# A change to a kernel

A Trainium2 kernel in raw Bass. Each change is traced through the code before it is run; then its result is given, and at the end why.

## The inputs

From the reference program:

~~~python
D_MODEL = 1024
BATCH = 1
SEQ = 1024
DEPTH = 1
M_WIDTH = D_MODEL // 2
M_HEADS = 4
M_HEAD_DIM = M_WIDTH // M_HEADS
M_CHUNK = 64
M_CONV = 4
N_WIDTH = D_MODEL - M_WIDTH
N_HEADS = 8
N_KV_GROUPS = 2
N_HEAD_DIM = N_WIDTH // N_HEADS
KV_WIDTH = N_KV_GROUPS * N_HEAD_DIM
CMP_BLOCK = 32
CMP_STRIDE = 16
CMP_HIDDEN = 2 * N_HEAD_DIM
SLC_BLOCK = 64
SLC_TOPK = 16
WINDOW = 512
NSA_Q_BLOCK = 32
ROPE_THETA = 10000.0
MOE_GROUPS = 4
EXPERTS_PER_GROUP = 8
N_EXPERTS = MOE_GROUPS * EXPERTS_PER_GROUP
TOP_K_IN_GROUP = 2
EXPERT_FF = D_MODEL // 2
MOE_ROW_BLOCK = 128
RMS_EPS = 1e-6
IN_WIDTHS = (M_WIDTH, M_WIDTH, M_WIDTH, M_WIDTH, M_HEADS, M_HEADS, N_WIDTH, KV_WIDTH, KV_WIDTH, KV_WIDTH, KV_WIDTH, KV_WIDTH, KV_WIDTH, 3 * N_HEADS)
IN_WIDTH = sum(IN_WIDTHS)
kernel_name = 'hybrid_mlstm_nsa_hmoe_block'
~~~

The reference program's inputs, by name, type and shape:

~~~text
x: float32 [1, 1024, 1024]
c: float32 [1, 1024]
positions: int32 [1, 1024]
ada_w: float32 [1, 1024, 6144]
ada_b: float32 [1, 6144]
norm_mix_pre: float32 [1, 1024]
norm_mix_post: float32 [1, 1024]
norm_ffn_pre: float32 [1, 1024]
norm_ffn_post: float32 [1, 1024]
w_in: float32 [1, 1024, 3360]
mlstm_conv_w: float32 [1, 4, 1024]
mlstm_gate_b: float32 [1, 8]
mlstm_head_norm: float32 [1, 512]
cmp_pe_k: float32 [1, 32, 64]
cmp_w1_k: float32 [1, 2048, 128]
cmp_w2_k: float32 [1, 128, 64]
cmp_pe_v: float32 [1, 32, 64]
cmp_w1_v: float32 [1, 2048, 128]
cmp_w2_v: float32 [1, 128, 64]
w_out: float32 [1, 1024, 1024]
router_grp_w: float32 [1, 1024, 4]
router_grp_b: float32 [1, 4]
router_exp_w: float32 [1, 1024, 32]
router_exp_b: float32 [1, 32]
expert_w1: float32 [1, 32, 1024, 512]
expert_w3: float32 [1, 32, 1024, 512]
expert_w2: float32 [1, 32, 512, 1024]
~~~

## The kernel

This version passes the check below. Parts that the changes do not touch are left out, as marked.

~~~python
from contextlib import ExitStack
import numpy as np
import concourse.bass as bass
from concourse import mybir
F32 = mybir.dt.float32
I32 = mybir.dt.int32
BF16 = mybir.dt.bfloat16
ALU = mybir.AluOpType
ACT = mybir.ActivationFunctionType
AX = mybir.AxisListType
P = 128
S = D = 1024
NT = S // P
KT = D // P
CH = S // 512
HD = 64
# ... lines 17 to 22 left out
NE = 32
# ... lines 24 to 28 left out
COS, SIN = 8192, 9216
CONV = 10240
MKT = 12294
# ... lines 32 to 34 left out
QT = RING0 + 8192
KSL, KWN, KCT = QT + 4096, QT + 5120, QT + 6144
VV = QT + 8224
MQT = VV + 2048
YM = MQT + 4096
SMALL = YM + 4096
WORDS = 53200
MH_SCALE = float(np.float32(P ** -0.5))
TWO_PI = 2 * np.pi
PI2_MID = float(np.round((TWO_PI - 6.28125) * 2 ** 21) / 2 ** 21)
PI2 = (6.28125, PI2_MID, TWO_PI - 6.28125 - PI2_MID)
# ... lines 46 to 53 stand in the diff
TWICE = ORDER.index(3)
assert ORDER[TWICE + 1] == NE
CAP_STEPS = (7, 14, 27)
# ... lines 57 to 61 left out
STEP_ROWS = [rows_of(place) for place in ORDER]
# ... lines 63 to 65 left out
    first, last = [], []
# ... lines 67 to 85 left out
OVER_FILLS = [[16 * fills[j] for j in slots] for slots in OVER_SLOT]
# ... lines 87 to 92 stand in the diff
    jobs += [("tok", t) for t in range(NT)] + [("kwn", c) for c in range(CH)] + ["gT"]
    for j in range(4):
        jobs += [("q", j, c) for c in range(CH)] + [("ada", 4)] * (j == 2)
    jobs += ["gcol", ("ada", 5)] + [(n, c) for n in ("kc", "ksl", "vc") for c in range(CH)] + [("ada", 6)]
    for j in range(4):
        jobs += [("mq", j, c) for c in range(CH)] + [("ada", 6 + j)] * (j > 0)
    for j in range(4):
        jobs += [("mk", j, c) for c in range(CH)] + [("ada", 10 + j)] * (j < 2)
    jobs += [("chid", 0), ("chid", 1), "kcmp", "vcmp"]
    jobs += [("mv", t) for t in range(NT)]
    jobs += [("S", 0), ("kr", 0)]
    for c in range(NT):
# ... lines 105 to 117 stand in the diff
    w_out = d["w_out"].rearrange("(k p) n -> p k n", p=P)
# ... lines 119 to 133 left out
IT_KWN, IT_NQ, IT_KC, IT_MQ, IT_MK, IT_MV, IT_MO = 4, 6, 7, 10, 12, 16, 19
# ... lines 135 to 141 stand in the diff
            return ctx.enter_context(nc.semaphore(name))
        arena = ctx.enter_context(nc.sbuf_tensor("arena", [P, WORDS], F32))
        ps = ctx.enter_context(nc.psum_tensor("ps", [P, 8, 512], F32))
        def view(at, *shape, parts=P):
            n = int(np.prod(shape))
            v = arena[0:parts, at:at + n]
            if len(shape) == 2:
                v = v.rearrange("p (a b) -> p a b", b=shape[1])
            if len(shape) == 3:
                v = v.rearrange("p (a b c) -> p a b c", b=shape[1], c=shape[2])
            return v
        small = [SMALL]
        def tiny(*shape, parts=P, dt=F32):
            at = small[0]
            small[0] += int(np.prod(shape))
            assert small[0] <= WORDS
            v = view(at, *shape, parts=parts)
            return v if dt is F32 else v.bitcast(dt)
# ... lines 160 to 164 left out
        ring = [view(RING0, KT, 512), view(RING0 + 4096, KT, 512), view(RING2, KT, 512)]
# ... lines 166 to 170 left out
        xn = view(XN, NT, D)
# ... lines 172 to 192 left out
        ident_b = tiny(P // 2).bitcast(BF16)
# ... lines 194 to 197 left out
        mod = tiny(48)
        scale1, shift1, scale2, shift2 = (tiny(KT) for _ in range(4))
# ... lines 200 to 216 left out
        eps_col = tiny(1)
# ... lines 218 to 232 left out
        d_old = nc.dram_tensor("d_old", (32, 1), F32).ap()
# ... lines 234 to 240 stand in the diff
        silu_c, ada_summed = sem("silu_c"), sem("ada_summed")
# ... lines 242 to 262 left out
        probs_T = [[view(MKT + 5120 + 512 * (2 * i + g), 512) for g in range(2)] for i in range(2)]
        out_T = [view(MKT + 7168 + 512 * k, 512) for k in range(2)]
# ... lines 265 to 277 stand in the diff
        iota_b, iota128 = view(MKT + 10604, NB), view(MKT + 10476, P)
        iota32, iota8, iota4 = view(MKT + 10388, NE), view(MKT + 10420, 8), view(MKT + 10428, 4)
        iota8m, iota4m = view(MKT + 10432, 8), view(MKT + 10440, 4)
        iota_o = view(MKT + 10340, NOV)
        tile_no = view(MKT + 10460, 2 * NT)
        key_bias, pos_id = view(MKT + 10664, NE), view(MKT + 10700, 1)
        lane_hot = view(RING0, NT * P).bitcast(BF16).rearrange("p (n l) -> p n l", l=P)
# ... lines 285 to 292 stand in the diff
        row_f64, row_f32 = tiny(CAP_STEPS[2] - CAP_STEPS[0]), tiny(NE - CAP_STEPS[2] + CAP_STEPS[1] - CAP_STEPS[0])
# ... lines 294 to 309 left out
        rank, slot, far = (route(NT, NE) for _ in range(3))
# ... lines 311 to 315 left out
        key, place, shrink, cap, excess, over, over_inc, base, jump, ones32, own = (route(NE) for _ in range(11))
# ... lines 317 to 345 left out
        d_x2 = nc.dram_tensor("d_x2", (S, D), F32).ap()
        scale_f, shift_f = view(QT + 8192, KT), view(QT + 8200, KT)
        d_mod = nc.dram_tensor("d_mod", (4, D), F32).ap()
        d_xn = nc.dram_tensor("d_xn", (2 * S, D), F32).ap()
        d_y = nc.dram_tensor("d_y", (2 * S, D), F32).ap()
        scores_ready, row_max, probs_ready = sem("scores_ready"), sem("row_max"), sem("probs_ready")
        turn_done, turned_read = [[sem(f"{n}{g}") for g in range(2)] for n in ("turn_done", "turned_read")]
        pv_done, out_copied, heads_done = sem("pv_done"), sem("out_copied"), sem("heads_done")
# ... lines 354 to 361 stand in the diff
        x2_stored, x2_in = [sem(f"x2_stored{i}") for i in range(2)], [sem(f"x2_in{t}") for t in range(NT)]
# ... lines 363 to 370 left out
        mod_hop = sem("mod_hop")
# ... lines 372 to 378 stand in the diff
            return [0] if kind == "c" else list(range(max(0, t - 4) if kind == "w" else 0, t + 1))
# ... lines 380 to 444 left out
        def evacuate_turned(eng, copy, e, g):
            q = TURN[e[1:]]
            eng.wait_ge(turn_done[g], TURNED_AT[(e[1:], g)])
            if q >= 2:
                eng.wait_ge(pv_done, q - 1)
            copy(probs_T[q % 2][g], ps[:, 4 + g, :]).then_inc(turned_read[g], 1)
        def turned_at(k, rows):
# ... lines 452 to 470 stand in the diff
            ring_slot.append(slot_)
            ring_total[slot_] += 16 * len(pieces)
            ring_want.append(ring_total[slot_])
        def end_stage(eng, k):
            eng.drain().then_inc(stage_end[k], 1)
            eng.wait_ge(stage_end[k], 4)
        def chain(eng, step):
            count = [0]
            def link(ins):
                count[0] += 1
                ins.then_inc(step, 1)
                eng.wait_ge(step, count[0])
# ... lines 483 to 488 left out
        def _(sp):
            rows = [(0, "ada_b"), (48, "norm_mix_pre"), (56, "norm_mix_post"), (64, "norm_ffn_pre"),
                    (72, "norm_ffn_post"), (80, "c"), (88, "mlstm_head_norm")]
            for at_row, name in rows:
                src = d[name].rearrange("(r p) -> r p", p=P)
                sp.dma_start(vec[at_row:at_row + src.shape[0], :], src).then_inc(vec_in, 16)
            sp.dma_start(vec[92:124, :], d["mlstm_conv_w"].rearrange("j (r p) -> (j r) p", p=P)).then_inc(vec_in, 16)
            def load_ring(i):
                was, j = ring_before[i], ring_slot[i]
                if was in ada_of and ada_of[was] < 4:
                    sp.wait_ge(psum_ready, JOB[("adam", ada_of[was])] + 1)
                elif was in ada_of:
                    sp.wait_ge(ada_summed, ada_of[was] - 3)
                elif was is not None:
                    sp.wait_ge(psum_ready, JOB[last_job[was]] + 1)
                for col, part, src in ITEMS[i][1]:
                    if i == IT_CMP:
                        dst = view(RING2 + col, 16, P)
                    else:
                        dst = ring[j][:, :, col:col + src.shape[2]]
# ... lines 509 to 515 stand in the diff
                for a, n in enumerate("kv"):
                    src = d["cmp_pe_" + n].rearrange("(j o) d -> o d j", o=2)
                    for o in range(2):
                        sp.dma_start(pairs_kv[a][o * HD:(o + 1) * HD, S:S + 16], src[o]).then_inc(const_in, 16)
            sp.dma_start(w2c[:, 0, :], d["cmp_w2_k"]).then_inc(const_in, 16)
            sp.dma_start(w2c[:, 1, :], d["cmp_w2_v"]).then_inc(const_in, 16)
            sp.dma_start(gate_b, d["mlstm_gate_b"].broadcast_to([P, 8])).then_inc(const_in, 16)
            sp.dma_start(freq, d["rope_cols"]).then_inc(const_in, 16)
            sp.dma_start(pos_i, d["positions"].broadcast_to([P, S])).then_inc(const_in, 16)
            for i in range(5, IT_WOUT):
                load_ring(i)
            sp.wait_ge(psum_ready, JOB[("chid", 1)] + 1)
# ... lines 528 to 530 left out
            sp.dma_start(a_old, d_old.rearrange("r a -> a r").broadcast_to([P, 32])).then_inc(decay_in, 16)
# ... lines 532 to 548 left out
            def load_weight(j, n, e):
                src = d[f"expert_w{n}"][bass.ds(e, 1)]
                if n == 2:
                    sp.dma_start(w_down[j], src.rearrange("a (k p) n -> p (a k) n", p=P)).then_inc(w_in[j], 16)
                else:
                    sp.dma_start(w_up[j], src.rearrange("a (p k) n -> p (a k) n", p=P)).then_inc(w_in[j], 16)
            def load_static(v):
                n, q = LOADS[v]
                load_weight(SLOT_OF[LOADS[v]], n, PINNED[ORDER[q]])
# ... lines 558 to 566 left out
            for i, row in enumerate((gm_row, gf_row)):
# ... lines 568 to 596 stand in the diff
                n, q = LOADS[v]
                place = ORDER[q]
                e = sp.value_load(expert_at[place:place + 1, 0:1], min_val=0, max_val=NE - 1)
# ... lines 600 to 619 left out
            def load_residual(t):
                sp.dma_start(x2_back[t], d_x2[t * P:(t + 1) * P, :]).then_inc(x2_in[t], 16)
# ... lines 622 to 626 left out
            sp.wait_ge(y_stored[(NQ + 1) % 2], 16 * (sp_blocks // 2) + STORES[NQ + 1] - 8 * NE)
# ... lines 628 to 634 stand in the diff
                sp.wait_ge(g_done, t + 1)
# ... lines 636 to 638 left out
        def _(pool):
# ... lines 640 to 670 left out
            pool.wait_ge(psum_ready, JOB[("mv", NT - 1)] + 1)
# ... lines 672 to 678 left out
            nc.gpsimd.affine_select(out=mask_w[:, 0:P], in_=mask_w[:, 0:P], compare_op=ALU.is_gt, fill=NEG, base=0,
# ... lines 680 to 686 stand in the diff
            for v_, n_, b_ in ((iota32, NE, 0), (iota8, 8, 0), (iota4, 4, 0), (iota8m, 8, -64), (iota4m, 4, -64),
# ... lines 688 to 694 left out
            for n in range(2):
                pool.wait_ge(ring_in[n], ring_want[IT_WOUT + n])
# ... lines 697 to 703 stand in the diff
            def gather_rows(q):
                rows, place = STEP_ROWS[q], ORDER[q]
# ... lines 706 to 710 left out
            def scatter_rows(q):
                rows, place, y = STEP_ROWS[q], ORDER[q], yo[q % 2]
                pool.wait_ge(yo_ready, q + 1)
                for width in parts_of(rows):
                    if width == P:
                        to, at_, y = d_y, row_tok[:, place:place + 1], yo[q % 2]
                    elif width == 64:
                        to, y = d_y.rearrange("r (a n) -> (r a) n", a=2), yo[q % 2][:, 0:512]
                        at_ = row_64[:, place - CAP_STEPS[0]:place - CAP_STEPS[0] + 1]
                    else:
                        to, y = d_y.rearrange("r (a n) -> (r a) n", a=4), yo[q % 2][:, 512:768]
                        j = place - CAP_STEPS[0] if rows == 96 else place - CAP_STEPS[2] + CAP_STEPS[1] - CAP_STEPS[0]
                        at_ = row_32[:, j:j + 1]
# ... lines 724 to 755 left out
        def _(act):
            link = chain(act, act_step)
            was_read(act, "vec")
            nc.scalar.activation(sc_rep, cols[:, 80:88].unsqueeze(2).broadcast_to([P, KT, 32]), ACT.Silu).then_inc(silu_c, 1)
# ... lines 760 to 766 stand in the diff
                                         accum_out=sum_sq[:, t:t + 1]).then_inc(sq_done, 1)
                act.wait_ge(norm_ms, c + 1)
                nc.scalar.activation(rstd[:, 4 * c:4 * c + 4], rstd[:, 4 * c:4 * c + 4], ACT.Sqrt).then_inc(norm_sqrt, 1)
# ... lines 770 to 776 left out
            for k in ON_ACT:
                for c in range(CH):
                    was_read(act, ("hT", c, k))
                nc.scalar.activation(hT[:, k, :], hT[:, k, :], ACT.Identity, scale=scale1[:, k:k + 1],
                                     bias=mod[:, k:k + 1]).then_inc(hT_act, 1)
# ... lines 782 to 884 left out
            for c in range(NT):
# ... lines 886 to 905 left out
                nc.scalar.activation(rs4[:, c % 2, :], ssq4[:, c % 2, :], ACT.Sqrt, scale=1.0 / P,
                                     bias=eps_col).then_inc(h_sqrt, 1)
            act.drain().then_inc(stage_end["C"], 1)
            for e in EVENTS:
                if e[0] == "scores":
# ... lines 911 to 917 left out
                    else:
                        n = key_count(t, kind)
                        for g in range(2):
                            act.wait_ge(row_max, u + g + 1)
                            p_ = probs[kind][g][h][:, 0:n]
                            nc.scalar.activation(p_, p_, ACT.Exp, scale=-1.0, bias=nmax[:, (u + g) % 8:(u + g) % 8 + 1],
                                                 accum_out=sums[:, t % 2, "csw".index(kind), 2 * h + g:2 * h + g + 1])\
# ... lines 925 to 927 left out
                if e[0] == "out_copy":
# ... lines 929 to 932 left out
                    nc.scalar.copy(out_T["sw".index(kind)], ps[:, 6, :]).then_inc(out_copied, 1)
# ... lines 934 to 970 stand in the diff
# ... lines 971 to 998 left out
            for j, t in enumerate(BY_PRODUCT):
                for k in range(2):
# ... lines 1001 to 1007 stand in the diff
                    act.wait_ge(g_summed, t // 2 + 1)
                    j = BY_PRODUCT.index(t)
                    return ps[:, 2 * j:2 * j + 2, :].rearrange("p a b -> p (a b)")
# ... lines 1011 to 1013 left out
            for t in range(NT):
# ... lines 1015 to 1018 left out
                nc.scalar.activation(junk_g, sum_of(t), ACT.Square, accum_out=sum_g[:, t % 2:t % 2 + 1]).then_inc(g_sq, 1)
                act.wait_ge(g_sq, t + 1)
                nc.scalar.activation(rs_g[:, t % 2:t % 2 + 1], sum_g[:, t % 2:t % 2 + 1], ACT.Sqrt, scale=1.0 / D,
                                     bias=eps_col).then_inc(g_sqrt, 1)
        @block.tensor
        def _(pe):
            def last_of(ins):
                ins.then_inc(psum_ready, 1)
# ... lines 1027 to 1269 left out
            def e_turn(t):
                for n, y in enumerate((ym, yn)):
                    b = claim(pe, ("yT", t, n))
                    for k in range(4):
                        last = nc.tensor.transpose(b[:, P * k:P * k + P], y[:, t, P * k:P * k + P], ident)
                    last_of(last)
# ... lines 1276 to 1282 stand in the diff
            def e_logits(t):
                b = claim(pe, ("lg", t))
                for k in range(KT):
                    if k % 4 == 0:
                        was_read(pe, ("xT2", t, k // 4))
                    last = nc.tensor.matmul(b[:, 0:36], h2T[:, k, :], w_router[:, k, :], start=(k == 0), stop=(k == KT - 1))
                last_of(last)
            def e_shift():
                pe.wait_ge(const_in, 208)
                pe.wait_ge(router_scaled, 2)
                b = claim(pe, "shift")
# ... lines 1294 to 1323 stand in the diff
            nc.tensor.matmul(b[:, 0:256], lower, hv, start=True, stop=True)
            last_of(nc.tensor.matmul(b[:, 256:512], ones_b, hv, start=True, stop=True))
# ... lines 1326 to 1426 left out
                    over_block(i, s)
# ... lines 1428 to 1434 stand in the diff
                                                start=(k == 0), stop=(k == 1))
                last.then_inc(g_summed, 1)
        @block.vector
        def _(dve):
# ... lines 1439 to 1654 left out
            for n_event, e in enumerate(EVENTS):
# ... lines 1656 to 1690 left out
                if e[0] == "out_turn":
# ... lines 1692 to 1700 left out
                    for k in (1, 0):
                        V.tensor_tensor(scaled[k], ps[:, 4 + k, :].rearrange("p (a n) -> p a n", n=HD),
                                        rsum[:, 1 + k, :].unsqueeze(2).broadcast_to([P, 8, HD]), ALU.mult).then_inc(outs_read[k], 1)
# ... lines 1704 to 1716 left out
            for edge in (64.0, 96.0):
# ... lines 1718 to 1773 stand in the diff
                return v.unsqueeze(2).broadcast_to([P, NT, n])
            def first_hot(onehot, index, values, best, eq, scratch, n, io, iom):
# ... lines 1776 to 1787 left out
            V.tensor_tensor(e2, m2, m1, ALU.subtract).then_inc(exp_args, 1)
# ... lines 1789 to 1859 left out
            read(V.tensor_tensor(row_tok, b[:, NB:2 * NB], tile_part, ALU.add), "table")
# ... lines 1861 to 1970 left out
~~~

## The check

Each version is built for the chip and then run in the instruction-level simulator with its race detector on. The run must end, and the outputs must be finite and agree with the reference within bounds. A version can fail by a data race, a semaphore race, a deadlock, NaN or inf, wrong values, a read of memory that it has not written, or a refusal by the build. The simulator fills memory that was never written with NaN and refuses most reads of bytes that still belong to an earlier tile.

## Change 1, to the kernel above

~~~diff
--- before.py
+++ after.py
@@ -46,8 +46,14 @@
 PI_IN = 3.1415925
 ROUND = 1.5 * 2 ** 23
 XN = MQT
-SLOT = [0, 4096, 8192, QT, QT + 4096, MQT, YM, MKT, MKT + 4096, MKT + 8192]
+SLOT = [0, QT, QT + 4096, MQT, YM, 4096, 8192, MKT, MKT + 4096, MKT + 8192]
 NS = 10
+PAIRS = NT // 2
+BY_NORM = [t for i in range(PAIRS) for t in (2 * i + 1, 2 * i)]
+NTH = {t: n for n, t in enumerate(BY_NORM)}
+PRODUCTS = (1, 6, 7, 5, 2, 4, 3)
+def product_at(i, m):
+    return 7 * i + PRODUCTS.index(m) + 1
 PINNED = (0, 16, 31)
 ORDER = [0, 27, 1, 28, 2, 29, 14, 7, 30, 15, 8, 16, 3, 32, 17, 9, 18, 19, 4, 10, 20, 21, 5, 11, 22, 23, 12, 6, 24, 25, 13, 26, 31]
 NQ = len(ORDER)
@@ -87,6 +93,10 @@
 STORES = [0, 0]
 for rows in STEP_ROWS:
     STORES.append(STORES[-2] + 16 * len(parts_of(rows)))
+TURN_BANKS = (1, 2, 3)
+P_BANK = {6: 6, 4: 6, 7: 7, 5: 0, 3: 0}
+def product_bank(i, m):
+    return P_BANK[m] if m in P_BANK else 4 + i % 2
 def job_list():
     jobs = ["vec"] + [("hT", 0, k) for k in range(KT)] + [("adam", 0)] + [("hT", 1, k) for k in range(4)]
     jobs += [("adam", 1)] + [("hT", 1, k) for k in range(4, KT)] + [("adam", 2), ("adam", 3), "ada03"]
@@ -105,13 +115,20 @@
         jobs += [("mo", c)]
         jobs += [("S", c + 1)] * (c + 1 < NT) + [("kr", c + 1)] * (c + 2 < NT) + [("num", c, p) for p in range(2)]
         jobs += [("kv", c, p) for p in range(2) if c + 1 < NT] + [("int", c, p) for p in range(2)]
-    jobs += [("yT", 0, 0), ("yT", 0, 1)]
-    for t in range(NT):
-        before = [("xT2", t - 1, 0), ("xT2", t - 1, 1)] if t else []
-        jobs += [("yT", t + 1, n) for n in range(2) if t + 1 < NT]
-        jobs += [("out", t, 0)] + before + [("out", t, 1)] + [("lg", t - 1) if t else "shift"]
-    jobs += [("xT2", NT - 1, 0), ("xT2", NT - 1, 1), ("lg", NT - 1), "rank", "table"]
-    return {n: i for i, n in enumerate(jobs)}
+    n_before = len(jobs)
+    jobs += [("yT", t, n) for t in range(2) for n in range(2)] + ["shift"]
+    for i in range(PAIRS + 1):
+        for t in (2 * i - 1, 2 * i - 2) if i else ():
+            jobs += [("xT2", t, 0), ("xT2", t, 1), ("lg", t)]
+        if i + 1 < PAIRS:
+            jobs += [("yT", t, n) for t in (2 * i + 2, 2 * i + 3) for n in range(2)]
+    jobs += ["rank", "table"]
+    place, used = {}, [0] * 8
+    for i, n in enumerate(jobs):
+        b = i % 8 if i < n_before else TURN_BANKS[(i - n_before) % len(TURN_BANKS)]
+        place[n] = (b, used[b])
+        used[b] += 1
+    return {n: i for i, n in enumerate(jobs)}, place
 def ring_items(d):
     w_in = d["w_in"].rearrange("(k p) n -> p k n", p=P)
     ada = d["ada_w"].rearrange("(k p) n -> p k n", p=P)
@@ -135,7 +152,7 @@
 IT_ADA = {0: 0, 1: 1, 2: 2, 3: 3, 4: 5, 5: 8, 6: 9, 7: 11, 8: 13, 9: 14, 10: 15, 11: 17}
 IT_CMP, IT_WOUT = 18, 20
 def build(nc, d, out):
-    JOB = job_list()
+    JOB, PLACE = job_list()
     ITEMS = ring_items(d)
     with ExitStack() as ctx:
         def sem(name):
@@ -234,7 +251,7 @@
         psum_ready = sem("psum_ready")
         bank_read = [sem(f"bank_read{i}") for i in range(8)]
         ring_in = [sem(f"ring_in{i}") for i in range(3)]
-        vec_in, x_in, const_in = sem("vec_in"), [sem(f"x_in{t}") for t in range(NT)], sem("const_in")
+        vec_in, tile_in, const_in = sem("vec_in"), [sem(f"tile_in{t}") for t in range(NT)], sem("const_in")
         pool_const, masks_in = sem("pool_const"), sem("masks_in")
         sq_done, norm_ms, norm_sqrt, xn_done = sem("sq_done"), sem("norm_ms"), sem("norm_sqrt"), sem("xn_done")
         mod_ready = sem("mod_ready")
@@ -265,13 +282,18 @@
         scaled = [view(KCT + 512 + 512 * k, 8, HD) for k in range(2)]
         mask_s, mask_w = view(10240, S), view(10240 + S, 640)
         ones_sq = view(MKT + 9472, P)
-        lower, ones_b = (view(MKT + 9600 + 64 * i, P // 2).bitcast(BF16) for i in range(2))
+        lower, ones_b = view(MKT + 12238, P // 2).bitcast(BF16), ident_b
         E0 = MKT
         xt = [view(E0 + D * i, D) for i in range(2)]
-        yT = [view(E0 + D * (2 + i), KT, P) for i in range(2)]
-        y_row, junk_e = view(E0 + 4 * D, D), view(E0 + 5 * D, D)
-        xn2 = [view(E0 + D * (6 + i), D) for i in range(2)]
-        h2T = view(E0 + 8 * D, KT, P)
+        yT = [view(E0 + D * (2 + i), KT, P) for i in range(4)]
+        y_row = [view(E0 + D * (6 + i), D) for i in range(2)]
+        xn2 = [view(6656, D), view(E0 + 8704, D)]
+        h2T = view(5632, KT, P)
+        junk_e = view(7680, 512)
+        s1, s2, s4 = (view(4096 + 512 * i, 4, P) for i in range(3))
+        t1 = [view(COS + 512 * k, 512) for k in range(4)]
+        t2 = [view(at_, 512) for at_ in (E0 + 8192, MKT + 10702, MKT + 11214, MKT + 11726)]
+        t4 = [view(10240 + 512 * k, 512) for k in range(4)]
         logits = view(MKT + 9728, NT, 36)
         w_router = view(MKT + 10016, KT, 36)
         b_router = view(MKT + 10304, 36)
@@ -285,8 +307,8 @@
         tok_hot = view(RING0 + 2 * NT * P, 2 * NT * NB).bitcast(BF16).rearrange("p (n a b) -> p n a b", a=2, b=NB)
         pair_cmp = view(RING0, NE, NE)
         gm_row, gf_row = view(VV, D), view(VV + D, D)
-        ys, y_base, rs_y, xs_, rs_x = tiny(2), tiny(1), tiny(1), tiny(1), tiny(2)
-        w_shift = view(E0 + 7 * D, KT, 36)
+        ys, y_base, rs_y, xs_, rs_x = tiny(2, 2), tiny(2), tiny(2), tiny(2), tiny(2)
+        w_shift = view(6656, KT, 36)
         gates2 = tiny(2, NT)
         row_tok = tiny(NB, dt=I32)
         row_f = tiny(NB)
@@ -354,8 +376,10 @@
         out_turned, outs_read = sem("out_turned"), [sem(f"outs_read{k}") for k in range(2)]
         wout_scaled, xt_in = sem("wout_scaled"), [sem(f"xt_in{i}") for i in range(2)]
         rows_in, router_scaled, x2_half = sem("rows_in"), sem("router_scaled"), sem("x2_half")
-        y_sq, y_sqrt, x2_done = sem("y_sq"), sem("y_sqrt"), sem("x2_done")
-        x_sq, x_sqrt, xn2_done = sem("x_sq"), sem("x_sqrt"), sem("xn2_done")
+        y_sqrt, x2_done = sem("y_sqrt"), sem("x2_done")
+        x_sqrt, xn2_done = sem("x_sqrt"), sem("xn2_done")
+        p_done, p1_out, u_done, c_done = sem("p_done"), sem("p1_out"), sem("u_done"), sem("c_done")
+        s_ready, t_ready, t4_ready = sem("s_ready"), sem("t_ready"), sem("t4_ready")
         xn_stored = [sem(f"xn_stored{i}") for i in range(2)]
         exp_args, exps_done, hots_ready, slots_hot, toks_hot = sem("exp_args"), sem("exps_done"), sem("hots_ready"), sem("slots_hot"), sem("toks_hot")
         w_in = [sem(f"w_in{j}") for j in range(NS)]
@@ -372,7 +396,6 @@
         stage_f = sem("stage_f")
         idx_seen, store_seen = sem("idx_seen"), sem("store_seen")
         row_f_ready, parts_in, parts_ready = sem("row_f_ready"), sem("parts_in"), sem("parts_ready")
-        y_in = [sem(f"y_in{i}") for i in range(NT)]
         g_scaled, g_added, g_sq, g_sqrt, g_done = (sem(n) for n in ("g_scaled", "g_added", "g_sq", "g_sqrt", "g_done"))
         out_stored, g_normed, g_summed, gate_diag = sem("out_stored"), sem("g_normed"), sem("g_summed"), sem("gate_diag")
         def key_blocks(t, kind):
@@ -452,19 +475,19 @@
             per = 4 if rows > 64 else 8
             return ps[:, k // per, rows * (k % per):rows * (k % per) + rows]
         def bank(name):
-            return ps[:, JOB[name] % 8, :]
+            return ps[:, PLACE[name][0], :]
         def claim(eng, name):
-            j = JOB[name]
-            if j >= 8:
-                eng.wait_ge(bank_read[j % 8], j // 8)
+            b, n = PLACE[name]
+            if n:
+                eng.wait_ge(bank_read[b], n)
             return bank(name)
         def ready(eng, name):
             eng.wait_ge(psum_ready, JOB[name] + 1)
             return bank(name)
         def read(ins, name):
-            ins.then_inc(bank_read[JOB[name] % 8], 1)
+            ins.then_inc(bank_read[PLACE[name][0]], 1)
         def was_read(eng, name):
-            eng.wait_ge(bank_read[JOB[name] % 8], JOB[name] // 8 + 1)
+            eng.wait_ge(bank_read[PLACE[name][0]], PLACE[name][1] + 1)
         ring_total, ring_want, ring_slot, ring_before = [0, 0, 0], [], [], []
         for i, (slot_, pieces) in enumerate(ITEMS):
             ring_before.append(max([n for n in range(i) if ring_slot[n] == slot_], default=None))
@@ -509,7 +532,7 @@
                     with nc.allow_non_contiguous_dma(reason="gate weights are 8 and 24 columns"):
                         sp.dma_start(dst, src).then_inc(ring_in[j], 16)
             for t in range(NT):
-                sp.dma_start(xn[:, t, :], d["x"][t * P:(t + 1) * P, :]).then_inc(x_in[t], 16)
+                sp.dma_start(xn[:, t, :], d["x"][t * P:(t + 1) * P, :]).then_inc(tile_in[t], 16)
             for i in range(5):
                 load_ring(i)
             with nc.allow_non_contiguous_dma(reason="small gate weights and columns, once"):
@@ -568,29 +591,37 @@
                 sp.dma_start(row, d_mod[2 + i:3 + i, :].broadcast_to([P, D])).then_inc(rows_in, 16)
             for t in range(2):
                 sp.dma_start(xt[t], d["x"][t * P:(t + 1) * P, :]).then_inc(xt_in[t], 16)
-            for v in range(5):
+            for v in range(3):
                 load_static(v)
-            for t in range(NT):
-                sp.wait_ge(x2_done, t + 1)
-                sp.dma_start(d_x2[t * P:(t + 1) * P, :], xt[t % 2]).then_inc(x2_stored[t % 2], 16)
-                sp.wait_ge(xn2_done, t + 1)
-                sp.dma_start(d_xn.rearrange("(k s) n -> s k n", k=2)[t * P:(t + 1) * P],
-                             xn2[t % 2].unsqueeze(1).broadcast_to([P, 2, D])).then_inc(xn_stored[t % 2], 16)
-                if t + 2 < NT:
-                    sp.wait_ge(x2_stored[t % 2], 16 * (t // 2) + 16)
+            for i in range(PAIRS):
+                tiles = (2 * i + 1, 2 * i)
+                for t in tiles:
+                    sp.wait_ge(x2_done, NTH[t] + 1)
+                    sp.dma_start(d_x2[t * P:(t + 1) * P, :], xt[t % 2]).then_inc(x2_stored[t % 2], 16)
+                if i == PAIRS - 1:
+                    sp.wait_ge(p_done, 7 * PAIRS)
+                    load_static(6)
+                for t in tiles:
+                    sp.wait_ge(xn2_done, NTH[t] + 1)
+                    sp.dma_start(d_xn.rearrange("(k s) n -> s k n", k=2)[t * P:(t + 1) * P],
+                                 xn2[t % 2].unsqueeze(1).broadcast_to([P, 2, D])).then_inc(xn_stored[t % 2], 16)
+                for t in tiles if i + 1 < PAIRS else ():
+                    sp.wait_ge(x2_stored[t % 2], 16 * i + 16)
                     sp.wait_ge(psum_ready, JOB[("xT2", t, 1)] + 1)
                     sp.dma_start(xt[t % 2], d["x"][(t + 2) * P:(t + 3) * P, :]).then_inc(xt_in[t % 2], 16)
-                if t == NT - 2:
+                if i == PAIRS - 2:
                     sp.wait_ge(psum_ready, JOB[("yT", NT - 1, 1)] + 1)
-                    load_static(5)
-                    load_static(6)
-            sp.wait_ge(psum_ready, JOB[("xT2", NT - 1, 1)] + 1)
+                    load_static(3)
+                    load_static(4)
             for s in range(2):
-                sp.wait_ge(x2_stored[s], 16 * NT // 2)
+                sp.wait_ge(x2_stored[s], 16 * PAIRS)
+            load_static(8)
+            sp.wait_ge(psum_ready, JOB[("xT2", 2 * PAIRS - 2, 1)] + 1)
             load_static(7)
+            sp.wait_ge(psum_ready, JOB[("lg", 2 * PAIRS - 2)] + 1)
             for s in range(2):
-                sp.wait_ge(xn_stored[s], 16 * NT // 2)
-            load_static(8)
+                sp.wait_ge(xn_stored[s], 16 * PAIRS)
+            load_static(5)
             sp.wait_ge(stage_end["E"], 4)
             sp.wait_ge(table_ready, 1)
             for v in range(NS - 1, len(LOADS)):
@@ -628,7 +659,7 @@
             sp.sem_inc(store_seen, 1)
             for t in range(NT):
                 for k, y in enumerate((y1, y2)):
-                    sp.dma_start(y[t], d_y[(k * NT + t) * P:(k * NT + t + 1) * P, :]).then_inc(y_in[t], 16)
+                    sp.dma_start(y[t], d_y[(k * NT + t) * P:(k * NT + t + 1) * P, :]).then_inc(tile_in[t], 16)
                 if t >= 2:
                     load_residual(t)
             for t in range(NT):
@@ -680,7 +711,6 @@
                                     pattern=[[1, P]], channel_multiplier=-1).then_inc(masks_in, 1)
             end_stage(pool, "C")
             link(nc.gpsimd.memset(ones_sq, 1.0))
-            link(nc.gpsimd.memset(ones_b, 1.0))
             link(nc.gpsimd.memset(lower, 0.0))
             link(nc.gpsimd.affine_select(out=lower, in_=lower, compare_op=ALU.is_gt, fill=-1.0, base=0,
                                          pattern=[[1, P]], channel_multiplier=-1))
@@ -697,7 +727,20 @@
                 for k in range(4):
                     w = ring[n][:, k, :]
                     nc.gpsimd.tensor_scalar(w, w, cols[:, 88 + k:89 + k], None, ALU.mult).then_inc(wout_scaled, 1)
+            pool.wait_ge(wout_scaled, 8)
+            for k in range(4):
+                nc.gpsimd.tensor_tensor(t1[k], ring[1][:, k, :], ring[0][:, k, :], ALU.subtract).then_inc(t_ready, 1)
+            for k in range(4):
+                pool.wait_ge(t_ready, k + 1)
+                nc.gpsimd.tensor_tensor(t2[k], ring[1][:, 4 + k, :], t1[k], ALU.subtract).then_inc(t_ready, 1)
+            for k in range(4):
+                w = ring[1][:, k, :]
+                nc.gpsimd.tensor_tensor(w, ring[1][:, 4 + k, :], w, ALU.subtract).then_inc(t_ready, 1)
             end_stage(pool, "D")
+            link(nc.gpsimd.memset(ones_b, 1.0))
+            for k in range(4):
+                pool.wait_ge(t_ready, 4 + k + 1)
+                nc.gpsimd.tensor_tensor(t4[k], ring[0][:, 4 + k, :], t2[k], ALU.subtract).then_inc(t4_ready, 1)
             for s in range(2):
                 pool.wait_ge(xn_stored[s], 16 * NT // 2)
             end_stage(pool, "E")
@@ -760,7 +803,7 @@
             nc.scalar.activation(sc_col, cols[:, 80:88], ACT.Silu).then_inc(silu_c, 1)
             for c in range(CH):
                 for t in range(4 * c, 4 * c + 4):
-                    act.wait_ge(x_in[t], 16)
+                    act.wait_ge(tile_in[t], 16)
                     if t >= 2:
                         act.wait_ge(sq_done, t - 1)
                     nc.scalar.activation(junk[:, t % 2, :], xn[:, t, :], ACT.Square,
@@ -934,37 +977,60 @@
             act.drain().then_inc(stage_end["D"], 1)
             def e_turned(t):
                 b = ready(act, ("yT", t, 0))
-                if t >= 2:
-                    act.wait_ge(psum_ready, JOB[("out", t - 2, 1)] + 1)
-                read(nc.scalar.copy(yT[t % 2][:, 0:4, :], b.rearrange("p (k n) -> p k n", n=P)), ("yT", t, 0))
+                if t >= 4:
+                    act.wait_ge(p_done, 7 * (t // 2 - 1))
+                read(nc.scalar.copy(yT[t % 4][:, 0:4, :], b.rearrange("p (k n) -> p k n", n=P)), ("yT", t, 0))
             def e_router(t):
                 b = ready(act, ("xT2", t, 0))
-                if t >= 1:
-                    act.wait_ge(psum_ready, JOB[("lg", t - 1)] + 1)
+                if NTH[t]:
+                    act.wait_ge(psum_ready, JOB[("lg", BY_NORM[NTH[t] - 1])] + 1)
                 last = nc.scalar.copy(h2T[:, 0:4, :], b.rearrange("p (k n) -> p k n", n=P))
                 read(last, ("xT2", t, 0))
+            def keep_first(i):
+                act.wait_ge(p_done, product_at(i, 1))
+                if i:
+                    act.wait_ge(x2_done, 2 * i)
+                nc.scalar.copy(y_row[0][:, 512:1024], ps[:, product_bank(i, 1), :]).then_inc(p1_out, 1)
+            def square(src, t, n):
+                link(nc.scalar.activation(junk_e, src, ACT.Square, accum_out=ys[:, t % 2, n:n + 1]))
+            def row_norm(t, n):
+                o = t % 2
+                link(nc.scalar.activation(y_base[:, o:o + 1], ys[:, o, 1 - n:2 - n], ACT.Identity, scale=1.0 / D, bias=eps_col))
+                nc.scalar.activation(rs_y[:, o:o + 1], ys[:, o, n:n + 1], ACT.Sqrt, scale=1.0 / D,
+                                     bias=y_base[:, o:o + 1]).then_inc(y_sqrt, 1)
+            def square_x(t):
+                act.wait_ge(x2_done, NTH[t] + 1)
+                if t >= 2:
+                    act.wait_ge(x_sqrt, NTH[t] - 1)
+                    act.wait_ge(xn_stored[t % 2], 16 * (t // 2))
+                link(nc.scalar.activation(xn2[t % 2], xt[t % 2], ACT.Square, accum_out=xs_[:, t % 2:t % 2 + 1]))
+                nc.scalar.activation(rs_x[:, t % 2:t % 2 + 1], xs_[:, t % 2:t % 2 + 1], ACT.Sqrt, scale=1.0 / D, bias=eps_col).then_inc(x_sqrt, 1)
             e_turned(0)
-            for t in range(NT):
-                if t + 1 < NT:
-                    e_turned(t + 1)
-                if t:
-                    act.wait_ge(x2_done, t)
-                    act.wait_ge(x_sq, t)
-                for n in range(2):
-                    b = ready(act, ("out", t, n))
-                    nc.scalar.activation(junk_e[:, 512 * n:512 * n + 512], b, ACT.Square, accum_out=ys[:, n:n + 1]).then_inc(y_sq, 1)
-                    act.wait_ge(y_sq, 2 * t + n + 1)
-                    if n == 0:
-                        link(nc.scalar.activation(y_base, ys[:, 0:1], ACT.Identity, scale=1.0 / D, bias=eps_col))
-                        if t:
-                            e_router(t - 1)
-                nc.scalar.activation(rs_y, ys[:, 1:2], ACT.Sqrt, scale=1.0 / D, bias=y_base).then_inc(y_sqrt, 1)
-                act.wait_ge(x2_done, t + 1)
-                nc.scalar.activation(junk_e, xt[t % 2], ACT.Square, accum_out=xs_).then_inc(x_sq, 1)
-                if t == NT - 1:
-                    e_router(t)
-                act.wait_ge(x_sq, t + 1)
-                nc.scalar.activation(rs_x[:, t % 2:t % 2 + 1], xs_, ACT.Sqrt, scale=1.0 / D, bias=eps_col).then_inc(x_sqrt, 1)
+            e_turned(1)
+            for i in range(PAIRS):
+                a, b = 2 * i, 2 * i + 1
+                keep_first(i)
+                if i:
+                    e_router(b - 2)
+                    e_router(a - 2)
+                act.wait_ge(c_done, 3 * i + 1)
+                square(y_row[1][:, 512:1024], b, 1)
+                if i + 1 < PAIRS:
+                    e_turned(a + 2)
+                act.wait_ge(p_done, product_at(i, 2))
+                square(ps[:, product_bank(i, 2), :], a, 0)
+                if i + 1 < PAIRS:
+                    e_turned(b + 2)
+                act.wait_ge(c_done, 3 * i + 2)
+                square(y_row[1][:, 0:512], b, 0)
+                row_norm(b, 0)
+                act.wait_ge(c_done, 3 * i + 3)
+                square(y_row[0][:, 512:1024], a, 1)
+                row_norm(a, 1)
+                square_x(b)
+                square_x(a)
+            e_router(NT - 1)
+            e_router(NT - 2)
             act.wait_ge(exp_args, 1)
             nc.scalar.activation(dg, dg, ACT.Exp).then_inc(exps_done, 1)
             nc.scalar.activation(e2, e2, ACT.Exp).then_inc(exps_done, 1)
@@ -1001,7 +1067,7 @@
                     nc.scalar.activation(diag_g[:, j, k, :], ident, ACT.Copy, scale=gates2[:, k, t:t + 1]).then_inc(gate_diag, 1)
             act.drain().then_inc(stage_f, 1)
             def scale_first(t):
-                act.wait_ge(y_in[t], 32)
+                act.wait_ge(tile_in[t], 48)
                 nc.scalar.activation(y1[t], y1[t], ACT.Copy, scale=gates2[:, 0, t:t + 1]).then_inc(g_scaled, 1)
             def sum_of(t):
                 if t in BY_PRODUCT:
@@ -1276,7 +1342,7 @@
             def e_turn_x(t):
                 for n in range(2):
                     b = claim(pe, ("xT2", t, n))
-                    pe.wait_ge((x2_half, x2_done)[n], t + 1)
+                    pe.wait_ge((x2_half, x2_done)[n], NTH[t] + 1)
                     for k in range(4):
                         last = nc.tensor.transpose(b[:, P * k:P * k + P], xt[t % 2][:, P * (4 * n + k):P * (4 * n + k) + P], ident)
                     last_of(last)
@@ -1294,30 +1360,73 @@
                 for k in range(KT):
                     last = nc.tensor.matmul(b[:, 0:36], ones_sq, w_shift[:, k, :], start=(k == 0), stop=(k == KT - 1))
                 last_of(last)
+            def e_product(i, m):
+                a, c = yT[2 * (i % 2)], yT[2 * (i % 2) + 1]
+                low, high = slice(0, 4), slice(4, 8)
+                left, right = {1: (a[:, low], ring[0][:, low]), 2: (a[:, high], ring[0][:, high]), 3: (s4, ring[1][:, high]),
+                               4: (c[:, high], t4), 5: (s1, t1), 6: (s2, t2), 7: (c[:, low], ring[1][:, low])}[m]
+                if m == 1:
+                    was_read(pe, ("yT", 2 * i, 0))
+                    if i >= 2:
+                        pe.wait_ge(x2_done, 2 * (i - 1))
+                if m == 2:
+                    was_read(pe, ("yT", 2 * i, 1))
+                    pe.wait_ge(p1_out, i + 1)
+                if m == 3:
+                    pe.wait_ge(s_ready, 4 * i + 4)
+                    pe.wait_ge(c_done, 3 * i + 1)
+                if m == 4:
+                    was_read(pe, ("yT", 2 * i + 1, 1))
+                    pe.wait_ge(u_done, 2 * i + 1)
+                    pe.wait_ge(t4_ready, 4)
+                if m == 5:
+                    pe.wait_ge(s_ready, 4 * i + 1)
+                    if i:
+                        pe.wait_ge(c_done, 3 * i)
+                if m == 6:
+                    pe.wait_ge(s_ready, 4 * i + 2)
+                    if i:
+                        pe.wait_ge(c_done, 3 * i - 1)
+                if m == 7:
+                    pe.wait_ge(s_ready, 4 * i + 3)
+                    if i:
+                        pe.wait_ge(u_done, 2 * i)
+                b = ps[:, product_bank(i, m), :]
+                for k in range(4):
+                    rhs = right[k] if isinstance(right, list) else right[:, k, :]
+                    last = nc.tensor.matmul(b, left[:, k, :], rhs, start=(k == 0 and m not in (2, 3)), stop=(k == 3),
+                                            skip_group_check=(m in (2, 3)))
+                last.then_inc(p_done, 1)
             pe.wait_ge(heads_done, NT - 1)
             pe.wait_ge(out_copied, 2 * NT)
             e_turn(0)
             pe.wait_ge(stage_end["D"], 4)
-            pe.wait_ge(wout_scaled, 8)
-            for t in range(NT):
-                if t + 1 < NT:
-                    e_turn(t + 1)
-                for n in range(2):
-                    was_read(pe, ("yT", t, n))
-                for n in range(2):
-                    b = claim(pe, ("out", t, n))
-                    w = ring[n]
-                    for k in range(KT):
-                        last = nc.tensor.matmul(b, yT[t % 2][:, k, :], w[:, k, :], start=(k == 0), stop=(k == KT - 1))
-                    last_of(last)
-                    if t and n == 0:
-                        e_turn_x(t - 1)
-                    if t and n == 1:
-                        e_logits(t - 1)
-                    if t == 0 and n == 1:
-                        e_shift()
-            e_turn_x(NT - 1)
-            e_logits(NT - 1)
+            e_turn(1)
+            e_shift()
+            for i in range(PAIRS + 1):
+                if i < PAIRS:
+                    e_product(i, 1)
+                    e_product(i, 6)
+                if i:
+                    e_turn_x(2 * i - 1)
+                if i < PAIRS:
+                    e_product(i, 7)
+                if i:
+                    e_logits(2 * i - 1)
+                    e_turn_x(2 * i - 2)
+                if i < PAIRS:
+                    e_product(i, 5)
+                if i:
+                    e_logits(2 * i - 2)
+                if i + 1 < PAIRS:
+                    e_turn(2 * i + 2)
+                if i < PAIRS:
+                    e_product(i, 2)
+                if i + 1 < PAIRS:
+                    e_turn(2 * i + 3)
+                if i < PAIRS:
+                    e_product(i, 4)
+                    e_product(i, 3)
             pe.wait_ge(hots_ready, 1)
             b = claim(pe, "rank")
             hv = hots.rearrange("p t e -> p (t e)")
@@ -1428,7 +1537,7 @@
             pe.drain().then_inc(stage_f, 1)
             pe.wait_ge(gate_diag, 8)
             for j, t in enumerate(BY_PRODUCT):
-                pe.wait_ge(y_in[t], 32)
+                pe.wait_ge(tile_in[t], 48)
                 for n in range(2):
                     for k, y in enumerate((y1, y2)):
                         last = nc.tensor.matmul(ps[:, 2 * j + n, :], diag_g[:, j, k, :], y[t][:, 512 * n:512 * n + 512],
@@ -1718,56 +1827,106 @@
                 link(V.scalar_tensor_tensor(part_of_4, pos_id, edge, part_of_4, ALU.is_ge, ALU.add))
             def e_turned(t):
                 b = ready(dve, ("yT", t, 1))
-                if t >= 2:
-                    dve.wait_ge(psum_ready, JOB[("out", t - 2, 1)] + 1)
-                read(V.tensor_copy(yT[t % 2][:, 4:8, :], b.rearrange("p (k n) -> p k n", n=P)), ("yT", t, 1))
+                if t >= 4:
+                    dve.wait_ge(p_done, 7 * (t // 2 - 1))
+                read(V.tensor_copy(yT[t % 4][:, 4:8, :], b.rearrange("p (k n) -> p k n", n=P)), ("yT", t, 1))
             def e_router(t):
                 b = ready(dve, ("xT2", t, 1))
-                if t >= 1:
-                    dve.wait_ge(psum_ready, JOB[("lg", t - 1)] + 1)
+                if NTH[t]:
+                    dve.wait_ge(psum_ready, JOB[("lg", BY_NORM[NTH[t] - 1])] + 1)
                 last = V.tensor_copy(h2T[:, 4:8, :], b.rearrange("p (k n) -> p k n", n=P))
                 read(last, ("xT2", t, 1))
             def e_logits(t):
                 b = ready(dve, ("lg", t))
                 read(V.scalar_tensor_tensor(logits[:, t, :], b[:, 0:36], rs_x[:, t % 2:t % 2 + 1], b_router, ALU.mult, ALU.add), ("lg", t))
-            e_turned(0)
-            dve.wait_ge(const_in, 208)
-            V.tensor_tensor(w_shift, w_router, mod[:, 24:32].unsqueeze(2).broadcast_to([P, KT, 36]), ALU.mult).then_inc(router_scaled, 1)
-            dve.wait_ge(router_scaled, 1)
-            V.tensor_tensor(w_router, w_router, scale2.unsqueeze(2).broadcast_to([P, KT, 36]), ALU.mult).then_inc(router_scaled, 1)
-            dve.wait_ge(rows_in, 32)
-            for t in range(NT):
-                if t + 1 < NT:
-                    e_turned(t + 1)
-                if t:
-                    e_router(t - 1)
-                dve.wait_ge(y_sqrt, t + 1)
-                link(V.reciprocal(rs_y, rs_y))
+            def left_sums(i):
+                a, c = yT[2 * (i % 2)], yT[2 * (i % 2) + 1]
+                for t in (2 * i, 2 * i + 1):
+                    was_read(dve, ("yT", t, 0))
+                was_read(dve, ("yT", 2 * i + 1, 1))
+                if i:
+                    dve.wait_ge(p_done, product_at(i - 1, 5))
+                V.tensor_tensor(s1, c[:, 0:4], c[:, 4:8], ALU.add).then_inc(s_ready, 1)
+                dve.wait_ge(s_ready, 4 * i + 1)
+                V.tensor_tensor(s2, s1, a[:, 0:4], ALU.subtract).then_inc(s_ready, 1)
+                V.tensor_tensor(c[:, 0:4], a[:, 0:4], c[:, 0:4], ALU.subtract).then_inc(s_ready, 1)
+            def last_left_sum(i):
+                dve.wait_ge(s_ready, 4 * i + 3)
+                was_read(dve, ("yT", 2 * i, 1))
+                if i:
+                    dve.wait_ge(p_done, product_at(i - 1, 3))
+                V.tensor_tensor(s4, yT[2 * (i % 2)][:, 4:8], s2, ALU.subtract).then_inc(s_ready, 1)
+            def product(i, m):
+                dve.wait_ge(p_done, product_at(i, m))
+                return ps[:, product_bank(i, m), :]
+            def add_x(t):
+                y, o = y_row[t % 2], t % 2
+                dve.wait_ge(y_sqrt, NTH[t] + 1)
+                link(V.reciprocal(rs_y[:, o:o + 1], rs_y[:, o:o + 1]))
                 for n in range(2):
                     half = slice(512 * n, 512 * n + 512)
-                    read(V.scalar_tensor_tensor(y_row[:, half], ready(dve, ("out", t, n)), rs_y, gm_row[:, half],
-                                                ALU.mult, ALU.mult), ("out", t, n))
+                    src = y[:, half] if t % 2 or n else ps[:, product_bank(t // 2, 2), :]
+                    link(V.scalar_tensor_tensor(y[:, half], src, rs_y[:, o:o + 1], gm_row[:, half], ALU.mult, ALU.mult))
                 dve.wait_ge(xt_in[t % 2], 16 * (t // 2) + 16)
                 for n in range(2):
                     half = slice(512 * n, 512 * n + 512)
-                    was_read(dve, ("out", t, n))
-                    V.tensor_tensor(xt[t % 2][:, half], xt[t % 2][:, half], y_row[:, half], ALU.add).then_inc((x2_half, x2_done)[n], 1)
-                if t == NT - 1:
-                    e_router(t)
-                if t == 0:
-                    b = ready(dve, "shift")
-                    read(V.tensor_tensor(b_router, b[:, 0:36], b_router, ALU.add), "shift")
-                    was_read(dve, "shift")
-                dve.wait_ge(x_sqrt, t + 1)
+                    V.tensor_tensor(xt[t % 2][:, half], xt[t % 2][:, half], y[:, half], ALU.add).then_inc((x2_half, x2_done)[n], 1)
+            def normed_x(t):
+                dve.wait_ge(x_sqrt, NTH[t] + 1)
                 rs = rs_x[:, t % 2:t % 2 + 1]
                 link(V.reciprocal(rs, rs))
                 if t >= 2:
                     dve.wait_ge(xn_stored[t % 2], 16 * (t // 2))
                 V.tensor_scalar(xn2[t % 2], xt[t % 2], rs, None, ALU.mult).then_inc(xn2_done, 1)
-                if t:
-                    e_logits(t - 1)
+            e_turned(0)
+            e_turned(1)
+            left_sums(0)
+            last_left_sum(0)
+            dve.wait_ge(const_in, 208)
+            V.tensor_tensor(w_shift, w_router, mod[:, 24:32].unsqueeze(2).broadcast_to([P, KT, 36]), ALU.mult).then_inc(router_scaled, 1)
+            dve.wait_ge(router_scaled, 1)
+            V.tensor_tensor(w_router, w_router, scale2.unsqueeze(2).broadcast_to([P, KT, 36]), ALU.mult).then_inc(router_scaled, 1)
+            b = ready(dve, "shift")
+            read(V.tensor_tensor(b_router, b[:, 0:36], b_router, ALU.add), "shift")
+            was_read(dve, "shift")
+            dve.wait_ge(rows_in, 32)
+            for i in range(PAIRS):
+                a, b = 2 * i, 2 * i + 1
+                u2, u3 = y_row[0][:, 512:1024], y_row[1][:, 0:512]
+                dve.wait_ge(p1_out, i + 1)
+                V.tensor_tensor(u2, product(i, 6), u2, ALU.add).then_inc(u_done, 1)
+                if i:
+                    e_router(b - 2)
+                    e_logits(b - 2)
+                dve.wait_ge(u_done, 2 * i + 1)
+                V.tensor_tensor(u3, product(i, 7), u2, ALU.add).then_inc(u_done, 1)
+                if i:
+                    e_router(a - 2)
+                dve.wait_ge(u_done, 2 * i + 2)
+                V.tensor_tensor(y_row[1][:, 512:1024], product(i, 5), u3, ALU.add).then_inc(c_done, 1)
+                if i:
+                    e_logits(a - 2)
+                if i + 1 < PAIRS:
+                    e_turned(a + 2)
+                    e_turned(b + 2)
+                    left_sums(i + 1)
+                dve.wait_ge(c_done, 3 * i + 1)
+                V.tensor_tensor(u3, product(i, 4), u3, ALU.add).then_inc(c_done, 1)
+                dve.wait_ge(c_done, 3 * i + 2)
+                add_x(b)
+                V.tensor_tensor(u2, product(i, 3), u2, ALU.add).then_inc(c_done, 1)
+                dve.wait_ge(c_done, 3 * i + 3)
+                add_x(a)
+                if i + 1 < PAIRS:
+                    last_left_sum(i + 1)
+                normed_x(b)
+                normed_x(a)
+            e_router(NT - 1)
             e_logits(NT - 1)
+            e_router(NT - 2)
+            e_logits(NT - 2)
             was_read(dve, ("lg", NT - 1))
+            was_read(dve, ("lg", NT - 2))
             lg = logits[:, :, 0:4]
             le = logits[:, :, 4:36].rearrange("p t (g e) -> p t g e", g=4)
             def over_last(v, n):
~~~

### Trace

1. Hunks in order.
- `SLOT` is permuted; `BY_NORM`, `NTH`, `PRODUCTS`, `product_at` are added.
- `TURN_BANKS`, `P_BANK`, and a `PLACE` map of (bank, use number) for jobs; "out" jobs vanish.
- `x_in` becomes `tile_in`, which also replaces `y_in`.
- `lower` moves to MKT+12238; `ones_b` becomes `ident_b`; four `yT`, two `y_row`, new places for `xn2`, `h2T`, `w_shift`; new `s*`, `t*`.
- Seven semaphores in; `y_sq`, `x_sq` and eight `y_in` out.
- `bank`/`claim`/`read`/`was_read` use `PLACE`.
- SP works in pairs, with another static-load order. Pool builds `t1`, `t2`, `t4` and changes `ring[1]` in place. ACT, PE and DVE stage E is rewritten as seven products per pair.

2. Algebra. A11, A12 are low and high k of the even tile, A21, A22 of the odd. `s1`=A21+A22, `s2`=s1-A11, S3=A11-A21 in place, `s4`=A12-s2. Pool gives `t1`=B12-B11, `t2`=B22-t1, `ring[1]` low=B22-B12, `t4`=B21-t2. Then u2=P1+P6, u3=u2+P7, C22=u3+P5, C21=u3+P4 (`t4` already has the flipped sign), C11=P1+P2, C12=u2+P5+P3. `start` is false for m 2 and 3: P2 goes to P1's bank 4+i%2, P3 to P5's bank 0. Both banks have bits set only by the earlier product of the same pair, so each adds, as the Trainium skill's PSUM page says of a matmul without `first_mm`. The values are right.

3. Do PE's increments follow JOB order? Visible jobs before the tail count 153: 22 up to "ada03", 84 up to "mv", 86 with S and kr, 67 in the chunk loop. 153%8=1, so ("yT",0,0) and ("yT",0,1) stay on banks 1 and 2, with 19 earlier uses each, as before; `e_turn(0)` ahead of stage D therefore touches the same banks. The tail list is yT0, yT1, shift, yT2, yT3, xT2/lg of 1, then 0, yT4, yT5. PE issues e_turn(0), e_turn(1), e_shift, e_turn(2), e_turn(3), then x1, lg1, x0, lg0, turn 4, turn 5. Same order; it closes.

4. Product order on PE is 1,6,7,5,2,4,3, equal to `PRODUCTS`, so `product_at(0,2)`=5 and `product_at(1,1)`=8 name the right increments.

5. Deadlock, pair 0. P1 needs ACT's `e_turned(0)`. P6, P7, P5 need `s_ready` 2, 3, 1, from `left_sums(0)`, which needs only yT0 and yT1. `e_shift` needs `router_scaled` 2, after `last_left_sum(0)` on DVE. P2 needs `p1_out` 1. e_turn(3) n=1 sits on bank 3, last held by yT(2,0), read by ACT after `c_done` 1; that follows P5. P4 needs `u_done` 1 and `t4_ready` 4; P3 needs `s_ready` 4 and `c_done` 1. No cycle.

6. Pair 1, the middle trip. P6 needs `s_ready` 6 and `c_done` 2. `e_turn_x(1)` uses banks 1 and 2, whose yT(2,1) and yT(3,0) were read in pair 0. lg1 on bank 3 needs yT(3,1), read by DVE. ACT passes `keep_first(1)` (p_done 8, x2_done 2), then `e_router(1)`, and `e_router(0)` after lg1. DVE reads lg1 before `u_done` 4. lg0 on bank 3 waits for that read. e_turn(5) n=0 takes bank 3 after DVE's `e_logits(0)`; n=1 takes bank 1 after ACT's `e_turned(4)`, which waits `c_done` 4 and `p_done` 7. It closes. Trip i=4 only does x7, lg7, x6, lg6, and both engines end with `e_router` for 7 then 6.

7. Bank conflicts. Bank 4+i%2: P2 waits for ACT's copy; ACT's square waits p_done; DVE's read waits `y_sqrt`; P1 of i≥2 waits `x2_done` 2(i-1), e.g. 2 for i=2. Bank 0: P5 waits `c_done` 3i, P3 `c_done` 3i+1. Bank 6: `u_done` 2i+1 and `c_done` 3i-1. Bank 7: `u_done` 2i. Every reuse has its reader counted.

8. SBUF reuse on the engines. S3 overwrites `c[:, 0:4]` after `s_ready` 4i+1, when `s1` has read it. `s1` is rewritten after P5 of the previous pair, `s4` after P3; `s2` after P6, which precedes P5. `yT[0]` is refilled after `p_done` 7. `y_row[0]` high is refilled after `x2_done` 2i. `rs_y` and `rs_x` are rewritten by ACT behind later `c_done`/`x2_done` values, past DVE's last use in program order. In-place normalisation waits `y_sqrt`, after ACT's squares. `xn2` as Square output waits `xn_stored` 16*(t//2), and DVE's write waits `x_sqrt`.

9. Overlaps. `xn2[1]` (MKT+8704 to 9728) covers `ones_sq` at MKT+9472, and `xn2[0]` covers `w_shift`. Could a square overwrite them before `e_shift`? `square_x(1)` waits `x2_done` 1, which DVE issues after `ready(dve, "shift")`. Closed. `ident_b` becomes ones only after pool's stage D end; PE's stage E transposes use `ident`, and PE sees the ones through `t4_ready`, which follows the linked memset.

10. Pool. t1→t2 waits `t_ready` k+1; `t_ready` 4 is reached before the in-place T3 loop, so t1's reads are over. `wout_scaled` 8 orders the scaled rows. PE sees t1, t2 and T3 through stage D. `t1` writes COS/SIN and `t2` writes MKT+8192.. and MKT+10702.. while stage D runs; who else uses these bytes there is in left-out lines. The places do stop at neighbours: 8704, 12238, and 10702 past `pos_id` at 10700. `lower` ends at MKT+12302; RING0 is left out.

11. SP loads, taking v as the slot number (the `LOADS` lines are left out). 0,1,2 hit 0, QT, QT+4096, formerly unconditional also. 3,4 hit MQT, YM after yT(7,1). 6 hits 8192 (t1, t4) after `p_done` 28. 8 hits MKT+4096 (yT[2], yT[3], y_row) after every x2 store. 7 hits xt and yT[0,1] after xT2(6,1) and `xn2_done` 8. 5 hits s*, h2T, xn2[0] after lg6 and `xn_stored` 64. `lower` meets slot 9 only after stage E. Closed.

12. `tile_in`: 16 from x, then 32 from the two y loads, so 48 is right on ACT and PE. Semaphores: ten out, seven in. `tiny` grows by five words. Operands: each DVE op has one PSUM input at most; Pool touches SBUF only.

13. Nothing printed fails. The riskiest access is Pool's stage D writing of `t1` and `t2`, resting on left-out buffer uses; among the printed ones it is `xn2[1]` over `ones_sq`, closed by `act.wait_ge(x2_done, NTH[t] + 1)` behind DVE's shift read. The forecast is a pass.

Verdict before the run: it passes the check (chance of passing: 77 in 100).

### Result

The version passed the check. It also gave the right result on a Trainium2 chip.

## Why change 1 passed

A near version produced NaN or inf:

~~~text
NonfiniteError: arena has 39 nan elements, 0.238037109375%
~~~

From that version to this one:

~~~diff
--- before.py
+++ after.py
@@ -283,5 +283,5 @@
         mask_s, mask_w = view(10240, S), view(10240 + S, 640)
         ones_sq = view(MKT + 9472, P)
-        lower, ones_b = (view(MKT + 9600 + 64 * i, P // 2).bitcast(BF16) for i in range(2))
+        lower, ones_b = view(MKT + 12238, P // 2).bitcast(BF16), ident_b
         E0 = MKT
         xt = [view(E0 + D * i, D) for i in range(2)]
@@ -712,5 +712,4 @@
             end_stage(pool, "C")
             link(nc.gpsimd.memset(ones_sq, 1.0))
-            link(nc.gpsimd.memset(ones_b, 1.0))
             link(nc.gpsimd.memset(lower, 0.0))
             link(nc.gpsimd.affine_select(out=lower, in_=lower, compare_op=ALU.is_gt, fill=-1.0, base=0,
@@ -739,4 +738,5 @@
                 nc.gpsimd.tensor_tensor(w, ring[1][:, 4 + k, :], w, ALU.subtract).then_inc(t_ready, 1)
             end_stage(pool, "D")
+            link(nc.gpsimd.memset(ones_b, 1.0))
             for k in range(4):
                 pool.wait_ge(t_ready, 4 + k + 1)
~~~

The weakest place is the pair of `rank` operands, `lower` and `ones_b`. `xn2[1]` is now `view(E0 + 8704, D)`, with `E0 = MKT`, so it covers MKT+8704 to MKT+9728. In the near version the two operands stood at MKT+9600 and MKT+9664, 64 words each: exactly the last 128 words of that tile. `square_x` and `normed_x` fill the tile for every odd t, all before `rank`, so the operands then held fp32 bytes read as bf16.

The message fits: 39 elements at 0.238037109375% make 16384 = 128 × 128, the size of either operand. It does not say which; `lower` is likely, being read first.

The version puts `lower` at MKT+12238, where `t2[3]` ends, and lets `ones_b` reuse `ident_b`. That needs the ones to come later: `link(nc.gpsimd.memset(ones_b, 1.0))` stands after `end_stage(pool, "D")`, whose wait for 4 lets the four compute engines finish stage D first. PE meets the ones through `pe.wait_ge(t4_ready, 4)`, since `link` waits for the memset before the first `t4` increment. The deciding rule is in the code: constants must not share words with a tile written between their fill and their last read.

The trace in hindsight. Steps 9 and 10 carried the decision: step 9 gives the extent of `xn2[1]` and orders the ones in `ident_b`, step 10 gives the new place of `lower`. Neither says that the old places, MKT+9600 to MKT+9728, lay under `xn2[1]`, so the reason for the move was missed. The recount agrees: 153 jobs before the tail, 19 earlier uses of banks 1 and 2, ten semaphores out and seven in, five more `tiny` words. Step 10 left open who else uses the bytes of `t1` and `t2` during stage D, and step 11 took v as the slot number without the `LOADS` lines; the run found no fault in either, and the chip gave the right result.

To carry over. When a change moves work tiles within a hand-addressed arena, list each constant view whose words the new tiles cover and compare its last read with the tile's first write; when a constant moves into a reused buffer, check that its fill follows the old contents' last reader.
